# A change to a kernel

A Trainium2 kernel in raw Bass. Each change is traced through the code before it is run; then its result is given, and at the end why.

## The inputs

From the reference program:

~~~python
D_MODEL = 1024
BATCH = 1
SEQ = 1024
DEPTH = 2
D_MIX = D_MODEL
HEAD_DIM = 64
NSA_WIDTH = D_MIX // 2
CONV_WIDTH = D_MIX - NSA_WIDTH
N_HEADS = NSA_WIDTH // HEAD_DIM
N_KV = 2
GROUP = N_HEADS // N_KV
N_CONV_GROUPS = CONV_WIDTH // HEAD_DIM
KV_W = N_KV * HEAD_DIM
N_BRANCH = 3
ROT_DIM = HEAD_DIM // 4
ROPE_THETA = 500000.0
CMP_LEN = 32
CMP_STRIDE = 16
CMP_HIDDEN = 128
SEL_BLOCK = 64
N_SEL = 8
WINDOW = 512
Q_BLOCK = 64
CONV_K = 3
D_FF = 2816
EPS = 1e-6
N_IN = NSA_WIDTH + 6 * KV_W + N_HEADS * N_BRANCH + 3 * CONV_WIDTH
kernel_name = "hymba_nsa_shortconv_convffn_adaln"
_drawn_inputs = setup_inputs
def setup_inputs(seed: int = 0) -> dict:
    key = jax.random.key(seed)
    ks = jax.random.split(key, 24)
    f32 = jnp.float32
    def nrm(k, shape, scale):
        return jax.random.normal(k, shape, f32) * scale
    x = nrm(ks[0], (BATCH, SEQ, D_MODEL), 1.0)
    c = nrm(ks[1], (BATCH, D_MODEL), 1.0)
    offs = jax.random.randint(ks[2], (BATCH, 1), 0, 4096, dtype=jnp.int32)
    positions = (offs + jnp.arange(SEQ, dtype=jnp.int32)[None, :]).astype(jnp.int32)
    return {
        "x": x,
        "c": c,
        "positions": positions,
        "w_mod": nrm(ks[3], (DEPTH, D_MODEL, 6 * D_MODEL), 0.5 * D_MODEL ** -0.5),
        "b_mod": nrm(ks[4], (DEPTH, 6 * D_MODEL), 0.02),
        "norm1_g": 1.0 + nrm(ks[5], (DEPTH, D_MODEL), 0.02),
        "w_in": nrm(ks[6], (DEPTH, D_MODEL, N_IN), D_MODEL ** -0.5),
        "cmp_pe_k": nrm(ks[7], (DEPTH, CMP_LEN, HEAD_DIM), 0.1),
        "cmp_w1_k": nrm(ks[8], (DEPTH, CMP_LEN * HEAD_DIM, CMP_HIDDEN), (CMP_LEN * HEAD_DIM) ** -0.5),
        "cmp_w2_k": nrm(ks[9], (DEPTH, CMP_HIDDEN, HEAD_DIM), CMP_HIDDEN ** -0.5),
        "cmp_pe_v": nrm(ks[10], (DEPTH, CMP_LEN, HEAD_DIM), 0.1),
        "cmp_w1_v": nrm(ks[11], (DEPTH, CMP_LEN * HEAD_DIM, CMP_HIDDEN), (CMP_LEN * HEAD_DIM) ** -0.5),
        "cmp_w2_v": nrm(ks[12], (DEPTH, CMP_HIDDEN, HEAD_DIM), CMP_HIDDEN ** -0.5),
        "conv_w": nrm(ks[13], (DEPTH, CONV_K, CONV_WIDTH), CONV_K ** -0.5),
        "grp_g_attn": 1.0 + nrm(ks[14], (DEPTH, NSA_WIDTH), 0.02),
        "grp_g_conv": 1.0 + nrm(ks[15], (DEPTH, CONV_WIDTH), 0.02),
        "w_out": nrm(ks[16], (DEPTH, D_MIX, D_MODEL), D_MIX ** -0.5),
        "norm2_g": 1.0 + nrm(ks[17], (DEPTH, D_MODEL), 0.02),
        "ffn_up": nrm(ks[18], (DEPTH, D_MODEL, 2 * D_FF), D_MODEL ** -0.5),
        "ffn_conv": nrm(ks[19], (DEPTH, CONV_K, 2 * D_FF), CONV_K ** -0.5),
        "ffn_down": nrm(ks[20], (DEPTH, D_FF, D_MODEL), D_FF ** -0.5),
        "final_g": 1.0 + nrm(ks[21], (D_MODEL,), 0.02),
    }
def setup_inputs(seed=0):
    import zlib
    import numpy as np
    out = dict(_drawn_inputs(seed))
    spreads = {}
    factors = {'norm1_g': 4.631,
     'cmp_pe_k': 8.0,
     'grp_g_attn': 8.0,
     'grp_g_conv': 8.0,
     'norm2_g': 6.64,
     'final_g': 7.461,
     'cmp_pe_v': 2.969}
    for name, (base, spread) in spreads.items():
        noise = np.random.default_rng([zlib.crc32(name.encode()), seed]).standard_normal(out[name].shape)
        drawn = base * np.exp(spread * noise) if base else spread * noise
        out[name] = __import__('jax').numpy.asarray(drawn.astype(out[name].dtype))
    for name, factor in factors.items():
        out[name] = (out[name] * factor).astype(out[name].dtype)
    return out
~~~

## The kernel

This version passes the check below. Parts that the changes do not touch are left out, as marked.

~~~python
from contextlib import ExitStack
# ... lines 2 to 7 stand in the diff
ACT = mybir.ActivationFunctionType
AX = mybir.AxisListType.X
P = 128
D = 1024
KD = D // P
S = 1024
HS = 512
NT = S // P
DEPTH = 2
HD = 64
NH = 8
NKV = 2
# ... lines 20 to 26 stand in the diff
EPS = 1e-6
BIG = -1e30
SCALE = HD ** -0.5
ROUND = 1.5 * 2.0 ** 23
TWO_PI = 6.283185307179586
# ... lines 32 to 34 left out
NVG = 2 * P + 3 * NH
GATE = 2 * P
PB_MOD, P_N1, P_N2, P_GA, P_GC, P_CW, P_T2 = 0, 48, 56, 64, 68, 72, 84
P_T0, P_T1 = 128, 172
# ... lines 39 to 45 stand in the diff
GROUPS = 192
RING = 96
SQ_FIRST, SQ_LAYER = 8, 20
VEC_CONV = 88
VEC_LAYER = 440
class Chain:
    def __init__(self, eng, sem):
        self.eng, self.sem, self.base, self.k, self.stack = eng, sem, 0, 0, []
# ... lines 54 to 58 left out
    def enter(self, iv, per):
        self.stack.append((self.base, self.k, per))
        self.base, self.k = self.base + self.k + iv * per, 0
    def leave(self, n):
        base, k, per = self.stack.pop()
        assert self.k == per, f"{self.sem}: {self.k} increments in a body said to have {per}"
        self.base, self.k = base, k + n * per
# ... lines 66 to 83 left out
def build(nc, x, c, positions, w_mod, b_mod, norm1_g, w_in, cmp_pe_k, cmp_w1_k, cmp_w2_k, cmp_pe_v,
          cmp_w1_v, cmp_w2_v, conv_w, grp_g_attn, grp_g_conv, w_out, norm2_g, ffn_up, ffn_conv,
          ffn_down, final_g, k_f32, k_mask, out):
    with ExitStack() as ctx:
        def sb(name, shape, dt=F32):
            return ctx.enter_context(nc.sbuf_tensor(name, shape, dt))
        def sem(name):
# ... lines 91 to 96 stand in the diff
        kT = big[:, 4:7, :]
        vcT = big[:, 7, :]
        kvpe = big[:, 8:12, :]
        att = big[:, 8:12, :].rearrange("p a (b f) -> p (a b) f", b=2)
        mixc = big[:, 12:16, :]
        cc_s = big[:, 16, :]
        cprod = big[:, 17, :]
        probs = hT[:, 4:6, :]
        probsT = hT[:, 6, :].rearrange("p (r f) -> p r f", r=2)
# ... lines 106 to 115 stand in the diff
        sq = sb("sq", [P, 2, S])
        acc = sb("acc", [P, S])
        rt = sb("rt", [P, S])
        kf = sb("kf", [P, k_f32.shape[1]])
        kb = sb("kb", [P, k_mask.shape[1]], BF16)
        qs = sb("qs", [P, NC, P])
        prow = sb("prow", [P, 3, P])
        prm = sb("prm", [P, NPRM])
        mod = sb("mod", [P, 48])
        gsc = sb("gsc", [P, 2, KD])
# ... lines 126 to 173 left out
        w_in_sem = [sem(f"w_in{i}") for i in range(2)]
        half_done = [sem(f"half_done{i}") for i in range(2)]
        w_used = [sem(f"w_used{i}") for i in range(2)]
# ... lines 177 to 180 left out
        mod_done = sem("mod_done")
# ... lines 182 to 189 left out
        xn_ready = sem("xn_ready")
        h_ready = sem("h_ready")
# ... lines 192 to 231 left out
        att_normed = sem("att_normed")
        attT_done = sem("attT_done")
        attT_ready = sem("attT_ready")
        wo_added = sem("wo_added")
# ... lines 236 to 241 stand in the diff
        fin_turned = sem("fin_turned")
        fin_copied = [sem(f"fin_copied{i}") for i in range(2)]
        out_done = [sem(f"out_done{i}") for i in range(2)]
        mod_part = sem("mod_part")
# ... lines 246 to 248 left out
        block = ctx.enter_context(nc.Block())
        def apart(eng):
            eng.sem_inc(waited, 1)
        @block.sync
        def _(sp):
            def load_mod(l, m, n):
                for b in range(2):
                    sp.wait_ge(wm_used[b], n + 1)
                    sp.dma_start(wm[:, b, :, :], w_mod[l, b * HS:b * HS + HS, bass.ds(m * P, 2 * P)].rearrange(
                        "(k p) f -> p k f", p=P)).then_inc(wm_in[b], 16)
            def load_w(slot, n, w, l, col, row0=0, nk=KD):
                sp.wait_ge(w_used[slot], n + 1)
                src = w[l, row0:row0 + nk * P, bass.ds(col, P)].rearrange("(k p) f -> p k f", p=P)
                sp.dma_start(wr[:, slot, 0:4, :], src[:, 0:4, :]).then_inc(w_in_sem[slot], 16)
                sp.dma_start(wr[:, slot, 4:nk, :], src[:, 4:nk, :]).then_inc(w_in_sem[slot], 16)
            sp.dma_start(crow[0:8, :], c.rearrange("o (k f) -> (o k) f", f=P)).then_inc(const_in, 16)
            sp.dma_start(crow[8:16, :], final_g.rearrange("(k f) -> k f", f=P)).then_inc(const_in, 16)
            sp.dma_start(kf[:, :], k_f32).then_inc(const_in, 16)
# ... lines 267 to 275 left out
            with sp.Fori(0, DEPTH) as l:
# ... lines 277 to 292 left out
                ml, wl = l * M_LAYER + M_FIRST, l * W_LAYER
                with sp.Fori(0, 2) as t:
                    for s in range(2):
                        sp.wait_ge(w_used[s], wl + W_Q + t + 1)
                        for g in range(2):
                            sp.dma_start(wr[:, s, :, 64 * g:64 * g + 64],
                                         w_in[l, :, bass.ds((t * 2 + s) * HD + 256 * g, HD)].rearrange(
                                             "(k p) f -> p k f", p=P)).then_inc(w_in_sem[s], 16)
# ... lines 301 to 304 left out
                for n in range(8):
                    s, w1 = n % 2, (cmp_w1_k, cmp_w1_v)[n // 4]
                    sp.wait_ge(w_used[s], wl + W_C1 + n // 2 + 1)
                    for h in range(2):
                        sp.dma_start(wr[64 * h:64 * h + 64, s, :, :],
                                     w1[l, (n % 4) * 512:(n % 4) * 512 + 512, :].rearrange(
                                         "(t d) f -> d t f", d=HD)).then_inc(w_in_sem[s], 16)
                sp.dma_start(wv[:, :, 0:P], w_in[l, :, COL_VS:COL_VS + P].rearrange(
                    "(k p) f -> p k f", p=P)).then_inc(wv_in, 16)
                sp.dma_start(wv[:, :, P:NVG], w_in[l, :, COL_VW:COL_VW + NVG - P].rearrange(
                    "(k p) f -> p k f", p=P)).then_inc(wv_in, 16)
                with sp.Fori(0, 2) as t:
                    for n in range(6):
                        col = COL_CONV + (512, 1024, 0)[n % 3] + (n // 3) * P
                        load_w(n % 2, wl + t * 3 + (W_CV + n // 2), w_in, l, t * (2 * P) + col)
                        if n < 4:
                            load_mod(l, t * 8 + (32 + 2 * n), ml + t * 4 + (8 + n))
                with sp.Fori(0, 4) as t:
# ... lines 323 to 336 stand in the diff
                    sp.dma_start(out[0, bass.ds((t * 2 + s) * P, P), :], raw[:, s, :]).then_inc(out_done[s], 16)
            for s in range(2):
                sp.wait_ge(out_done[s], 16 * 4)
        @block.tensor
        def _(pe):
            for s in range(2):
                pe.sem_inc(w_used[s], 1)
            pe.sem_inc(prow_turned, 1)
            pe.sem_inc(mod_done, 1)
            pe.sem_inc(t_done, 1)
            pe.sem_inc(pv_done, 1)
            pe.sem_inc(cs_done, 1)
            def mod_pair(n, col0):
                pe.wait_ge(wm_used[1], n + 2)
                for s in range(2):
                    mm = pe.matmul(ps[:, 7, bass.ds(col0 + s, 1)], accm[:, s * P:s * P + P], ones[:, 0:1],
                                   start=True, stop=True)
                mm.then_inc(mod_done, 1)
            def gemm(slot, n, rhs, nk=KD, before=None, after=None):
                pe.wait_ge(w_in_sem[slot], (n + 1) * 32)
                for hf in range(2):
                    for k in range(nk):
                        if before is not None and hf == 0:
                            before(k)
                        mm = pe.matmul(ps[:, 2 * slot + hf, :], wr[:, slot, k, :],
                                       rhs(k)[:, hf * HS:hf * HS + HS], start=(k == 0), stop=(k == nk - 1))
                    mm.then_inc((half_done, w_used)[hf][slot], 1)
                    if after is not None:
                        after(hf)
            def sum_squares(n):
                pe.wait_ge(sq_added, n + 2)
                for hf in range(2):
                    mm = pe.matmul(ps[:, 4 + hf, :], ones, acc[:, hf * HS:hf * HS + HS], start=True, stop=True)
# ... lines 370 to 372 left out
            with pe.Fori(0, 4) as t:
                for s in range(2):
                    pe.wait_ge(x_in[s], t * 16 + 16)
                    pe.wait_ge(x_kept[s], t + 1)
                    for k in range(KD):
                        mm = pe.transpose(ps[:, 2 * s + k // 4, (k % 4) * P:(k % 4) * P + P],
# ... lines 379 to 382 left out
            def scores(l, i, c, j):
                g, window = j % 2, j // 2
                tiles = key_tiles(i, window)
                nk = len(tiles) * P
                lo, hi = 64 * g, 64 * g + 64
# ... lines 388 to 390 left out
                for b in range((nk + HS - 1) // HS):
# ... lines 392 to 404 left out
                    mm = pe.matmul(bank[:, 0:w], qs[lo:hi, 0, :],
# ... lines 406 to 408 left out
            def turn(l, i, c, j):
                tiles = key_tiles(i, j // 2)
                pe.wait_ge(p_ready, l * JOBS + c * 4 + (16 * i + j + 3))
                for group in range(n_groups(i)):
                    r, before = ring_of(i, j, group)
                    pe.wait_ge(pt_ready[r], l * RING + before(c) + 1)
                    for a in range(4 * group, min(4 * group + 4, len(tiles))):
                        mm = pe.transpose(ps[:, 4 + r, (a % 4) * P:(a % 4) * P + P],
                                          probs[:, j % 2, a * P:a * P + P], ident)
                    mm.then_inc(t_done, 1)
            def weigh(l, i, c, j):
# ... lines 420 to 422 left out
                for group in range(n_groups(i)):
                    r, before = ring_of(i, j, group)
                    pe.wait_ge(pt_ready[r], l * RING + before(c) + 2)
                    for a in range(4 * group, min(4 * group + 4, len(tiles))):
                        mm = pe.matmul(ps[:, 6 + window, bass.ds(c * HD + 256 * g, HD)],
# ... lines 428 to 431 left out
            with pe.Fori(0, DEPTH) as l:
                wl, ml = l * W_LAYER, l * M_LAYER + M_FIRST
# ... lines 434 to 476 left out
                for t in range(NT):
                    if t >= 4:
                        pe.wait_ge(v_copied, l * NT + (t - 3))
                    for k in range(KD):
                        mm = pe.matmul(ps[:, t % 4, 0:NVG], hT[:, k, t * P:t * P + P], wv[:, k, :],
# ... lines 482 to 485 left out
                for kv in range(2):
                    for g in range(2):
                        lhs, rhs = (w2[:, 0, :], hid[:, 0, g, :]) if kv == 0 else (hid[:, 1, g, :], w2[:, 1, :])
                        mm = pe.matmul(ps[64 * g:64 * g + 64, 4 + kv, 0:HD], lhs, rhs, start=True, stop=True)
# ... lines 490 to 493 left out
                with pe.Fori(0, 2) as t:
                    def compressed(p):
                        u, step = p // 3, p % 3
                        n = l * NT + t * 4 + u
                        if step == 0:
                            pe.wait_ge(qsc_ready, n + 1)
                            pe.wait_ge(oc_read, n + 1)
                            for cc in range(NC):
                                for g in range(2):
                                    mm = pe.matmul(ps[:, 4 + g, cc * HD:cc * HD + HD],
# ... lines 504 to 506 left out
                        elif step == 1:
                            pe.wait_ge(pc_ready, n + 1)
                            pe.wait_ge(selT_ready, n + 1)
                            for cc in range(NC):
                                mm = pe.transpose(ps[:, 6, cc * P:cc * P + P],
                                                  pc[:, cc, :, :].rearrange("p g n -> p (g n)"), ident)
                            mm.then_inc(pcT_done, 1)
                        else:
                            pe.wait_ge(pcT_ready, n + 1)
                            for cc in range(NC):
                                for g in range(2):
                                    mm = pe.matmul(ps[:, 4 + g, 256 + cc * HD:256 + cc * HD + HD],
# ... lines 519 to 525 left out
                    for n in range(6):
                        free, count = ((cv_prod, 1), (cv_out, 1), (cc_copied, 1), (cv_prod, 2),
# ... lines 528 to 554 left out
                for k in range(4):
# ... lines 556 to 558 left out
                    for i in range(NT):
                        if k == 0:
                            pe.wait_ge(att_normed, l * NT + (i + 1))
                        mm = pe.transpose(ps[:, 2 * s + i // 4, (i % 4) * P:(i % 4) * P + P],
                                          att[:, i, k * P:k * P + P], ident)
                    mm.then_inc(attT_done, 1)
                pe.wait_ge(attT_ready, l * 4 + 4)
                pe.wait_ge(mixc_ready, l * 4 + 4)
                apart(pe)
                with pe.Fori(0, 4) as t:
                    for s in range(2):
# ... lines 570 to 593 stand in the diff
                if t >= 2:
                    pe.wait_ge(fin_copied[s], t // 2)
                for k in range(KD):
                    if t == 0:
                        pe.wait_ge(fin_ready, k + 1)
                    mm = pe.transpose(ps[:, 2 * s + k // 4, (k % 4) * P:(k % 4) * P + P],
                                      hT[:, k, t * P:t * P + P], ident)
                mm.then_inc(fin_turned, 1)
        @block.scalar
        def _(act):
            act.sem_inc(x_kept[0], 1)
            act.sem_inc(pj_copied, 3)
            act.sem_inc(p_ready, 2)
            act.sem_inc(pt_ready[1], 1)
            def slot(s):
                return ps[:, 2 * s:2 * s + 2, :].rearrange("p b f -> p (b f)")
            def square(src, s, n, ready=None):
                if ready is not None:
                    act.wait_ge(*ready)
                act.wait_ge(sq_added, n + 1)
                apart(act)
                act.activation(sq[:, s, :], src, ACT.Square).then_inc(sq_ready, 1)
# ... lines 616 to 626 stand in the diff
                act.wait_ge(x_turned, t * 2 + 1)
                act.activation(xT[:, :, bass.ds(t * 2 * P, P)],
                               slot(0).rearrange("p (k f) -> p k f", f=P), ACT.Copy).then_inc(x_kept[0], 1)
            act.wait_ge(angle_ready, 2)
# ... lines 631 to 634 left out
            for k in range(KD):
                square(xT[:, k, :], k % 2, k)
            def softmax(l, i, c, j):
                g, window = j % 2, j // 2
                nk = len(key_tiles(i, window)) * P
# ... lines 640 to 644 left out
                act.activation(probs[:, g, 0:nk], slot(g)[:, 0:nk], ACT.Exp, bias=smax[:, g, 1:2], scale=SCALE,
                               accum_out=ssum[:, i % 2, window, bass.ds(c + 4 * g, 1)]).then_inc(p_ready, 1)
            def keep_turned(l, i, c, j):
                for group in range(n_groups(i)):
                    r, _ = ring_of(i, j, group)
                    if r == 1:
                        w = (min(4 * group + 4, len(key_tiles(i, j // 2))) - 4 * group) * P
                        after = groups_through(i, c, j) - n_groups(i) + group + 1
                        act.wait_ge(t_done, l * GROUPS + after + 1)
                        act.wait_ge(pv_done, l * JOBS + c * 4 + (16 * i + j + 1))
                        act.activation(probsT[:, 1, 0:w], ps[:, 5, 0:w], ACT.Copy).then_inc(pt_ready[1], 1)
# ... lines 656 to 662 stand in the diff
                        if rope is not None and hf == 0:
                            act.wait_ge(rope_done, l * 14 + rope * 2 + 1)
                        act.activation(dst[:, hf * HS:hf * HS + HS], ps[:, 2 * s + hf, :],
                                       ACT.Copy).then_inc(pj_copied, 1)
                with act.Fori(0, 2) as t:
                    for s in range(2):
                        copy_chunk(s, wl + W_Q + t, t * 2 + s, raw[:, s, :], t * 2 + s - 1 if s else t * 2)
                for n, rope in enumerate((4, None, 5, 6)):
                    copy_chunk(n % 2, wl + W_K + n // 2, 4 + n, vcT if n == 1 else raw[:, n % 2, :], rope)
                for kv in range(2):
                    act.wait_ge(w_used[1], wl + W_C1 + 2 * kv + 2 + 1)
                    act.activation(hidt[:, :, 0:NCMP], ps[:, 2 * kv:2 * kv + 2, 0:NCMP], ACT.Exp,
                                   scale=-1.0).then_inc(hid_exp, 1)
                    act.wait_ge(hid_ready, l * 2 + kv + 1)
                for t in range(NT):
                    act.wait_ge(v_done, l * NT + (t + 1))
                    act.activation(gate[:, t, :], ps[:, t % 4, GATE:NVG], ACT.Exp, scale=-1.0).then_inc(gate_exp, 1)
                    act.activation(vals[:, t, :], ps[:, t % 4, 0:GATE], ACT.Copy).then_inc(v_copied, 1)
                with act.Fori(0, 2) as t:
                    for p in range(12):
                        n, m = p // 2, p // 2 // 3
                        mm = l * 4 + t * 2 + m
                        if p % 2:
                            if n % 3 == 0:
                                act.wait_ge(w_used[n % 2], wl + t * 3 + (W_CV + n // 2 + 2))
                                act.wait_ge(cv_prod, mm + 1)
                                act.activation(cc_s, slot(n % 2), ACT.Copy).then_inc(cc_copied, 1)
                            elif n % 3 == 1:
                                act.wait_ge(cv_prod, mm + 2)
                                apart(act)
                                act.activation(mixc[:, bass.ds(t * 2 + m, 1), :].rearrange("p a f -> p (a f)"),
                                               cprod, ACT.Identity,
                                               scale=prm[:, bass.ds(t * 2 + (P_CW + 8 + m), 1)]).then_inc(cv_tap, 1)
# ... lines 696 to 729 left out
                for k in range(4):
                    act.wait_ge(attT_done, l * 4 + (k + 1))
                    act.activation(hT[:, k, :], slot(k % 2), ACT.Identity,
                                   scale=prm[:, P_GA + k:P_GA + k + 1]).then_inc(attT_ready, 1)
                with act.Fori(0, 4) as t:
                    for s in range(2):
# ... lines 736 to 758 stand in the diff
                if t >= 2:
                    act.wait_ge(out_done[0], 16 * (t // 2))
                act.activation(raw[:, 0, :], slot(0), ACT.Copy).then_inc(fin_copied[0], 1)
        @block.gpsimd
        def _(pool):
            pool.sem_inc(sq_added, 2)
# ... lines 765 to 773 stand in the diff
                    steps = [(w, w, cact[:, 2, 4 * b:4 * b + 4].unsqueeze(2).to_broadcast([P, 4, 2 * P]), ALU.mult),
                             (w[:, 0:2, :], w[:, 0:2, :], w[:, 2:4, :], ALU.add)]
                    if b == 0:
                        steps += [(accm[:, :], w[:, 0, :], w[:, 1, :], ALU.add)]
                    else:
                        steps += [(w[:, 0, :], w[:, 0, :], w[:, 1, :], ALU.add),
                                  (accm[:, :], accm[:, :], w[:, 0, :], ALU.add)]
                    for dst, in0, in1, op in steps[:-1]:
                        summed.inc(pool.tensor_tensor(dst, in0, in1, op))
                        summed.wait()
                    if b == 1:
                        pool.wait_ge(wm_used[0], n + 2)
                    dst, in0, in1, op = steps[-1]
                    ins = pool.tensor_tensor(dst, in0, in1, op)
                    ins.then_inc(wm_used[b], 1)
# ... lines 789 to 793 left out
            def add(s, n, zeros):
                pool.wait_ge(sq_ready, n + 1)
                pool.wait_ge(sq_added, n + 2)
                pool.wait_ge(acc_zero, zeros)
                pool.tensor_tensor(acc[:, :], acc[:, :], sq[:, s, :], ALU.add).then_inc(sq_added, 1)
# ... lines 799 to 806 left out
            with pool.Fori(0, DEPTH) as l:
                summed.enter(l, 5 * M_LAYER)
                sl, z, ml = l * SQ_LAYER + SQ_FIRST, l * 3, l * M_LAYER + M_FIRST
# ... lines 810 to 814 left out
                with pool.Fori(0, 2) as t:
                    summed.enter(t, 5 * 4)
                    for p in range(12):
                        if p % 3 == 0:
# ... lines 819 to 822 left out
                            pool.tensor_copy(qs[:, :, :], qT[:, :, bass.ds(u * P, P)]).then_inc(qsc_ready, 1)
# ... lines 824 to 829 left out
                apart(pool)
                with pool.Fori(0, NT) as i:
                    with pool.Fori(0, NC) as cc:
                        pool.wait_ge(s_done, l * JOBS + i * 16 + cc * 4 + 1)
                        pool.tensor_copy(qs[:, 0, :], qT[:, bass.ds(cc, 1), bass.ds(i * P, P)].rearrange(
                            "p a f -> p (a f)")).then_inc(qs_ready, 1)
                zero(z + 2)
                with pool.Fori(0, 4) as t:
# ... lines 838 to 849 stand in the diff
            dve.sem_inc(x_kept[1], 1)
            dve.sem_inc(rope_done, 1)
            dve.sem_inc(cv_prod, 1)
            dve.sem_inc(cv_out, 1)
            dve.sem_inc(oc_read, 1)
            dve.sem_inc(selT_ready, 1)
            dve.sem_inc(pt_ready[0], 1)
            dve.sem_inc(o_read, 1)
            dve.sem_inc(s_done, 1)
# ... lines 859 to 864 stand in the diff
                v.inc(ins)
                v.wait()
            def slot(s):
                return ps[:, 2 * s:2 * s + 2, :].rearrange("p b f -> p (b f)")
            def at(t3, k):
                return t3[:, bass.ds(k, 1), :].rearrange("p a f -> p (a f)")
            def inverse_rms(n, count):
                dve.wait_ge(ss_done, n + 1)
                dve.tensor_scalar(rt[:, :], ps[:, 4:6, :].rearrange("p b f -> p (b f)"), 1.0 / count, EPS,
                                  ALU.mult, ALU.add).then_inc(ms_ready, 1)
# ... lines 875 to 885 left out
            dve.tensor_tensor(cact[:, 2, :], cst[:, 0:8], cact[:, 0, :], ALU.mult).then_inc(cact_ready, 1)
            with dve.Fori(0, 4) as t:
                dve.wait_ge(x_turned, t * 2 + 2)
                dve.tensor_copy(xT[:, :, bass.ds((t * 2 + 1) * P, P)],
                                slot(1).rearrange("p (k f) -> p k f", f=P)).then_inc(x_kept[1], 1)
# ... lines 891 to 903 left out
            def row_max(l, i, c, j):
                g = j % 2
                nk = len(key_tiles(i, j // 2)) * P
# ... lines 907 to 909 left out
            def keep_turned(l, i, c, j):
                for group in range(n_groups(i)):
                    r, _ = ring_of(i, j, group)
# ... lines 913 to 938 left out
            with dve.Fori(0, DEPTH) as l:
                v.enter(l, VEC_LAYER)
                wl, ml = l * W_LAYER, l * M_LAYER + M_FIRST
# ... lines 942 to 1108 left out
                dve.tensor_scalar(ssq[:, 1, :], ssq[:, 0, :], 1.0 / 512, EPS, ALU.mult, ALU.add).then_inc(att_ms, 1)
                dve.wait_ge(att_rms, l + 1)
                own(dve.reciprocal(ssq[:, 0, :], ssq[:, 1, :]))
                for i in range(NT):
                    dve.tensor_scalar(att[:, i, :], att[:, i, :], ssq[:, 0, i:i + 1], None,
                                      ALU.mult).then_inc(att_normed, 1)
                with dve.Fori(0, 4) as t:
                    for s in range(2):
                        dve.wait_ge(w_used[s], wl + W_WO + t + 2)
                        xd = at(xT, t * 2 + s)
# ... lines 1119 to 1127 stand in the diff
                        for s in range(2):
                            dve.wait_ge(u_tap, l * (2 * NF) + t * 2 + (2 * f0 + s + 1))
                            for back, tap0 in ((1, P_T1), (2, P_T0)):
                                ins = dve.scalar_tensor_tensor(
                                    out=raw[:, s, back:S], in0=slot(s)[:, 0:S - back],
                                    scalar=prm[:, bass.ds(t + (tap0 + f0 + NF * s), 1)],
                                    in1=raw[:, s, back:S], op0=ALU.mult, op1=ALU.add)
                                if back == 1:
                                    own(ins)
# ... lines 1137 to 1152 stand in the diff
                dve.scalar_tensor_tensor(out=hT[:, k, :], in0=xT[:, k, :], scalar=cst[:, 8 + k:9 + k],
                                         in1=rt[:, :], op0=ALU.mult, op1=ALU.mult).then_inc(fin_ready, 1)
            for t in range(1, NT, 2):
                dve.wait_ge(fin_turned, t + 1)
                if t >= 2:
                    dve.wait_ge(out_done[1], 16 * (t // 2))
                dve.tensor_copy(raw[:, 1, :], slot(1)).then_inc(fin_copied[1], 1)
def shape_constants():
# ... lines 1161 to 1164 left out
    rope = np.zeros((P, P), f32)
# ... lines 1166 to 1211 left out
~~~

## The check

Each version is built for the chip and then run in the instruction-level simulator with its race detector on. The run must end, and the outputs must be finite and agree with the reference within bounds. A version can fail by a data race, a semaphore race, a deadlock, NaN or inf, wrong values, a read of memory that it has not written, or a refusal by the build. The simulator fills memory that was never written with NaN and refuses most reads of bytes that still belong to an earlier tile. The race detector takes semaphore waits and drains, with what follows from them, as order. Queue order serves between TensorE's matmuls and transposes, except in the row-tile case below; on another engine it does not order a compute instruction's write after an earlier compute instruction's read, whatever the distance. It also counts as data races, when nothing orders them, two engines on one PSUM bank and 32-partition quadrant, reads included; two matmuls from different row tiles of one tiling mode into one bank and quadrant; and two Pool instructions in which different Q7 cores both read or both write the same 16 partitions, the cores being counted from each operand's start partition. A wait on an engine's compute instruction covers its earlier compute instructions. Most reads of SBUF or PSUM bytes last written under another tensor's name are refused, padding included.

## Change 1, to the kernel above

~~~diff
--- before.py
+++ after.py
@@ -2,6 +2,7 @@
 import concourse.bass as bass
 from concourse import mybir
 F32 = mybir.dt.float32
+F32R = mybir.dt.float32r
 BF16 = mybir.dt.bfloat16
 I32 = mybir.dt.int32
 ALU = mybir.AluOpType
@@ -20,7 +21,7 @@
 NC = NH // NKV
 DFF = 2816
 NF = DFF // P
-ROUNDS = ((0, 8), (8, 7), (15, 7))
+ROUNDS = ((0, 4), (4, 4), (8, 4), (12, 4), (16, 3), (19, 3))
 NCMP = 63
 NBLK = 16
 NSEL = 8
@@ -39,7 +40,10 @@
 P_PEK, P_PEV = 216, 248
 NPRM = 280
 W_LAYER = 52
-W_Q, W_K, W_C1, W_CV, W_WO, W_UP = 0, 2, 4, 8, 14, (18, 30, 41)
+W_Q, W_K, W_C1, W_CV, W_WO, W_FF = 0, 2, 4, 8, 14, 18
+W_ROUND = tuple(sum(nf + 2 for _, nf in ROUNDS[:r]) for r in range(len(ROUNDS)))
+W_FFN = W_LAYER - W_FF
+ADDED = KD * len(ROUNDS)
 M_LAYER = 24
 M_FIRST = 8
 JOBS = NT * NC * 4
@@ -91,6 +95,16 @@
             return ctx.enter_context(nc.semaphore(name))
         ps = ctx.enter_context(nc.psum_tensor("ps", [P, 8, HS], F32))
         xT = sb("xT", [P, KD, S])
+        with ExitStack() as over:
+            def split(name, shape):
+                return over.enter_context(nc.sbuf_tensor(name, shape, F32R))
+            h_lo = split("h_lo", [P, KD, S])
+            y_hi = split("y_hi", [P, 4, S])
+            y_lo = split("y_lo", [P, 4, S])
+            h_hi = split("h_hi", [P, KD, S])
+            w_hi = split("w_hi", [P, 2, S])
+            split("tables", [P, 2, S])
+            w_lo = split("w_lo", [P, 2, S])
         hT = sb("hT", [P, KD, S])
         big = sb("big", [P, 20, S])
         qT = big[:, 0:4, :]
@@ -106,10 +120,9 @@
         wv = big[:, 15:18, :].rearrange("p a f -> p (a f)")[:, 0:KD * NVG].rearrange(
             "p (k f) -> p k f", k=KD)
         vals = big[:, 6:8, :].rearrange("p a (b f) -> p (a b) f", f=2 * P)
-        ycat = big[:, 0:8, :]
         cosT, sinT = big[:, 18, :], big[:, 19, :]
+        wr = sb("wr", [P, 2, KD, P])
         gate = sb("gate", [P, NT, 3 * NH])
-        wr = sb("wr", [P, 2, KD, P])
         wm = sb("wm", [P, 2, KD // 2, 2 * P])
         accm = sb("accm", [P, 2 * P])
         raw = sb("raw", [P, 2, S])
@@ -236,6 +249,12 @@
         u_tap = sem("u_tap")
         u_ready = sem("u_ready")
         silu_ready = sem("silu_ready")
+        w_high = [sem(f"w_high{i}") for i in range(2)]
+        w_split = [sem(f"w_split{i}") for i in range(2)]
+        h_high = sem("h_high")
+        prod_ready = sem("prod_ready")
+        y_high = sem("y_high")
+        dn_done = sem("dn_done")
         y_ready = sem("y_ready")
         dn_added = sem("dn_added")
         fin_ready = sem("fin_ready")
@@ -323,14 +342,20 @@
                     for s in range(2):
                         load_w(s, wl + W_WO + t, w_out, l, (t * 2 + s) * P)
                 for r, (f0, nf) in enumerate(ROUNDS):
+                    w0 = wl + W_FF + W_ROUND[r]
                     with sp.Fori(0, nf) as t:
                         for s in range(2):
-                            load_w(s, wl + W_UP[r] + t, ffn_up, l, t * P + (f0 * P + s * DFF))
-                    with sp.Fori(0, 4) as t:
+                            load_w(s, w0 + t, ffn_up, l, t * P + (f0 * P + s * DFF))
+                        if r < 2:
+                            load_mod(l * -1 + 1, t * 2 + 8 * r, ml + 16 + 4 * r + t)
+                    with sp.Fori(0, 2) as t:
                         for s in range(2):
-                            load_w(s, wl + W_UP[r] + nf + t, ffn_down, l, (t * 2 + s) * P, f0 * P, nf)
-                            if r == len(ROUNDS) - 1:
-                                load_mod(l * -1 + 1, t * 4 + 2 * s, ml + 16 + t * 2 + s)
+                            sp.wait_ge(w_used[s], w0 + nf + t + 1)
+                            src = ffn_down[l, f0 * P:f0 * P + nf * P, bass.ds((t * 2 + s) * (2 * P), 2 * P)].rearrange(
+                                "(k p) f -> p k f", p=P)
+                            dst = wr[:, s, :, :].rearrange("p (k b) f -> p k (b f)", b=2)
+                            sp.dma_start(dst[:, 0:2, :], src[:, 0:2, :]).then_inc(w_in_sem[s], 16)
+                            sp.dma_start(dst[:, 2:nf, :], src[:, 2:nf, :]).then_inc(w_in_sem[s], 16)
             with sp.Fori(0, 4) as t:
                 for s in range(2):
                     sp.wait_ge(fin_copied[s], t + 1)
@@ -570,24 +595,61 @@
                         pe.wait_ge(wo_added, l * 8 + t * 2 + (s + 1))
                         gemm(s, wl + W_WO + t, lambda k: hT[:, k, :] if k < 4 else mixc[:, k - 4, :])
                 sum_squares(l * SQ_LAYER + SQ_FIRST + 12)
+                def three(out, w, k, cols, hi, lo, first, last):
+                    for m, (a, b) in enumerate(((w_hi, hi), (w_hi, lo), (w_lo, hi))):
+                        mm = pe.matmul(out, a[:, w, k:k + P], b[:, cols], start=first and m == 0,
+                                       stop=last and m == 2)
+                    return mm
+                def up(r, t, pair):
+                    f0, nf = ROUNDS[r]
+                    for s in range(2):
+                        pe.wait_ge(w_split[s], l * W_FFN + t + (W_ROUND[r] + 1))
+                        pe.wait_ge(u_ready, l * (2 * NF) + t * 2 + (2 * f0 + s + 1))
+                        if s == 1 and r > 0:
+                            pe.wait_ge(dn_added, l * ADDED + (KD * r + 2))
+                        for hf in range(2):
+                            cols = slice(hf * HS, hf * HS + HS)
+                            for k in range(KD):
+                                if s == 0 and hf == 0 and r == 0 and isinstance(t, int):
+                                    pe.wait_ge(h_ready, l * 16 + (8 + k + 1))
+                                mm = three(ps[:, 2 * s + hf, :], s, k * P, cols, h_hi[:, k, :], h_lo[:, k, :],
+                                           k == 0, k == KD - 1)
+                            if hf == 1:
+                                mm.then_inc(w_used[s], 1)
+                            elif s == 0 and pair is not None:
+                                mod_pair(ml + 16 + pair, pair * 2)
+                def down(r, t, s):
+                    f0, nf = ROUNDS[r]
+                    first = isinstance(t, int) and t == 0 and s == 0
+                    pe.wait_ge(w_split[s], l * W_FFN + t + (W_ROUND[r] + nf + 1))
+                    groups = [(k, b) for ks in (range(nf - 1), (nf - 1,)) for b in range(2) for k in ks]
+                    for k, b in groups:
+                        if k == 0:
+                            if first:
+                                pe.wait_ge(u_ready, l * (2 * NF) + (2 * (f0 + nf) + b + 1))
+                            else:
+                                pe.wait_ge(dn_added, l * ADDED + t * 4 + (KD * r + 2 * s + b + 1))
+                        if first and k == nf - 1 and b == 0:
+                            pe.wait_ge(y_ready, l * NF + (f0 + nf + 1))
+                        for hf in range(2):
+                            mm = three(ps[:, 2 * b + hf, :], s, (2 * k + b) * P, slice(hf * HS, hf * HS + HS),
+                                       y_hi[:, k, :], y_lo[:, k, :], k == 0, k == nf - 1)
+                        if k == nf - 1:
+                            mm.then_inc((dn_done, w_used[s])[b], 1)
                 for r, (f0, nf) in enumerate(ROUNDS):
-                    pe.wait_ge(dn_added, l * 24 + (8 * r + 2))
+                    pe.wait_ge(dn_added, l * ADDED + (KD * r + (1 if r else 2)))
                     apart(pe)
-                    with pe.Fori(0, nf) as t:
+                    if r == 0 or r == 2:
+                        up(r, 0, 7 if r == 2 else None)
+                        with pe.Fori(1, nf) as t:
+                            up(r, t, t - 1 if r == 0 else None)
+                    else:
+                        with pe.Fori(0, nf) as t:
+                            up(r, t, t + 3 if r == 1 else None)
+                    pe.wait_ge(y_ready, l * NF + (f0 + nf))
+                    for t in range(2):
                         for s in range(2):
-                            pe.wait_ge(u_ready, l * (2 * NF) + t * 2 + (2 * f0 + s + 1))
-                            gemm(s, wl + W_UP[r] + t, lambda k: hT[:, k, :],
-                                 before=(lambda k: pe.wait_ge(h_ready, l * 16 + (8 + k + 1)))
-                                 if s == 0 and r == 0 else None)
-                    pe.wait_ge(u_ready, l * (2 * NF) + (2 * (f0 + nf) + 2))
-                    pe.wait_ge(y_ready, l * NF + (f0 + nf + 1))
-                    apart(pe)
-                    with pe.Fori(0, 4) as t:
-                        for s in range(2):
-                            pe.wait_ge(dn_added, l * 24 + t * 2 + (8 * r + s + 1))
-                            gemm(s, wl + W_UP[r] + nf + t, lambda k: ycat[:, k, :], nk=nf)
-                            if r == len(ROUNDS) - 1:
-                                mod_pair(ml + 16 + t * 2 + s, t * 4 + 2 * s)
+                            down(r, t, s)
             sum_squares(DEPTH * SQ_LAYER + SQ_FIRST)
             for t in range(NT):
                 s = t % 2
@@ -616,11 +678,11 @@
             def root(n):
                 act.wait_ge(ms_ready, n + 1)
                 act.activation(rt[:, :], rt[:, :], ACT.Sqrt).then_inc(rms_ready, 1)
-            def shift(n, mod0):
+            def shift(n, mod0, dst, done):
                 for k in range(KD):
                     act.wait_ge(xn_ready, n + (k + 1))
-                    act.activation(hT[:, k, :], hT[:, k, :], ACT.Identity,
-                                   bias=mod[:, mod0 + k:mod0 + k + 1]).then_inc(h_ready, 1)
+                    act.activation(dst[:, k, :], hT[:, k, :], ACT.Identity,
+                                   bias=mod[:, mod0 + k:mod0 + k + 1]).then_inc(done, 1)
             act.wait_ge(cst_ready, 1)
             act.activation(cact[:, 0, :], cst[:, 0:8], ACT.Exp, scale=-1.0).then_inc(c_exp, 1)
             with act.Fori(0, 4) as t:
@@ -656,7 +718,7 @@
             with act.Fori(0, DEPTH) as l:
                 wl, sl = l * W_LAYER, l * SQ_LAYER + SQ_FIRST
                 root(l * 3)
-                shift(l * 16, 0)
+                shift(l * 16, 0, hT, h_ready)
                 def copy_chunk(s, n, chunk, dst, rope):
                     for hf in range(2):
                         act.wait_ge((half_done, w_used)[hf][s], n + 1 + hf)
@@ -736,23 +798,46 @@
                         square(xT[:, bass.ds(t * 2 + s, 1), :].rearrange("p a f -> p (a f)"), s,
                                sl + 4 + t * 2 + s, (wo_added, l * 8 + t * 2 + (s + 3)))
                 root(l * 3 + 2)
-                shift(l * 16 + 8, 24)
+                def high_weights(s, n, width=S):
+                    act.wait_ge(w_in_sem[s], (wl + W_FF + n + 1) * 32)
+                    apart(act)
+                    act.activation(w_hi[:, s, 0:width], wr[:, s, :, :].rearrange("p k f -> p (k f)")[:, 0:width],
+                                   ACT.Copy).then_inc(w_high[s], 1)
+                for s in range(2):
+                    high_weights(s, 0)
+                shift(l * 16 + 8, 24, h_hi, h_high)
                 act.wait_ge(sq_added, sl + 12 + 2)
                 for r, (f0, nf) in enumerate(ROUNDS):
-                    with act.Fori(0, nf) as t:
+                    last = r == len(ROUNDS) - 1
+                    w0 = W_ROUND[r]
+                    def up(t, width):
                         for s in range(2):
                             if s == 0:
-                                act.wait_ge(y_ready, l * NF + t + (f0 + 1))
-                            act.wait_ge(w_used[s], wl + W_UP[r] + t + 2)
+                                act.wait_ge(prod_ready, l * NF + t + (f0 + 1))
+                            act.wait_ge(w_used[s], wl + t + (W_FF + w0 + 2))
                             apart(act)
                             act.activation(raw[:, s, :], slot(s), ACT.Identity,
                                            scale=prm[:, bass.ds(t + (P_T2 + f0 + NF * s), 1)]).then_inc(u_tap, 1)
+                            high_weights(s, t + (w0 + 1), width)
                         act.wait_ge(u_ready, l * (2 * NF) + t * 2 + (2 * f0 + 1 + 2))
+                        act.wait_ge(y_ready, l * NF + t + (f0 + 1))
+                        apart(act)
                         act.activation(sq[:, 0, :], raw[:, 0, :], ACT.Silu).then_inc(silu_ready, 1)
-                with act.Fori(0, 4) as t:
-                    for s in range(2):
-                        square(xT[:, bass.ds(t * 2 + s, 1), :].rearrange("p a f -> p (a f)"), s,
-                               sl + 12 + t * 2 + s, (dn_added, l * 24 + t * 2 + (16 + s + 3)))
+                        act.wait_ge(prod_ready, l * NF + t + (f0 + 2))
+                        apart(act)
+                        act.activation(y_hi[:, bass.ds(t, 1), :].rearrange("p a f -> p (a f)"), sq[:, 0, :],
+                                       ACT.Copy).then_inc(y_high, 1)
+                    with act.Fori(0, nf - 1) as t:
+                        up(t, S)
+                    up(nf - 1, nf * 2 * P)
+                    for t in range(2):
+                        for s in range(2):
+                            if not (last and t == 1):
+                                high_weights(s, w0 + nf + t + 1, S if t else nf * 2 * P)
+                            if last:
+                                for b in range(2):
+                                    m = 4 * t + 2 * s + b
+                                    square(xT[:, m, :], b, sl + 12 + m, (dn_added, l * ADDED + (KD * r + m + 3)))
             root(DEPTH * 3)
             for t in range(0, NT, 2):
                 act.wait_ge(fin_turned, t + 1)
@@ -765,9 +850,10 @@
             for b in range(2):
                 pool.sem_inc(wm_used[b], 1)
             summed = Chain(pool, mod_part)
-            def mod_products(n):
-                pool.wait_ge(mod_done, n + 1)
-                for b in range(2):
+            def mod_products(n, halves=(0, 1)):
+                if 0 in halves:
+                    pool.wait_ge(mod_done, n + 1)
+                for b in halves:
                     pool.wait_ge(wm_in[b], n * 16 + 16)
                     apart(pool)
                     w = wm[:, b, :, :]
@@ -838,12 +924,38 @@
                     for s in range(2):
                         add(s, sl + 4 + t * 2 + s, z + 3)
                 zero(z + 3)
-                with pool.Fori(0, 4) as t:
-                    summed.enter(t, 10)
-                    for s in range(2):
-                        mod_products(ml + 16 + t * 2 + s)
-                        add(s, sl + 12 + t * 2 + s, z + 4)
-                    summed.leave(4)
+                def low(out, whole, high, ready, count, done):
+                    pool.wait_ge(ready, count)
+                    apart(pool)
+                    pool.tensor_tensor(out, whole, high, ALU.subtract).then_inc(done, 1)
+                def low_weights(s, n, width=S):
+                    low(w_lo[:, s, 0:width], wr[:, s, :, :].rearrange("p k f -> p (k f)")[:, 0:width],
+                        w_hi[:, s, 0:width],
+                        w_high[s], l * W_FFN + n + 1, w_split[s])
+                for s in range(2):
+                    low_weights(s, 0)
+                for r, (f0, nf) in enumerate(ROUNDS):
+                    last = r == len(ROUNDS) - 1
+                    def up(t, width):
+                        for s in range(2):
+                            if r < 2:
+                                mod_products(ml + 16 + 4 * r + t, (s,))
+                            low_weights(s, t + (W_ROUND[r] + 1), width)
+                        low(y_lo[:, bass.ds(t, 1), :].rearrange("p a f -> p (a f)"), sq[:, 0, :],
+                            y_hi[:, bass.ds(t, 1), :].rearrange("p a f -> p (a f)"),
+                            y_high, l * NF + t + (f0 + 1), y_ready)
+                    with pool.Fori(0, nf - 1) as t:
+                        summed.enter(t, 5 if r < 2 else 0)
+                        up(t, S)
+                        summed.leave(nf - 1)
+                    up(nf - 1, nf * 2 * P)
+                    for t in range(2):
+                        for s in range(2):
+                            if not (last and t == 1):
+                                low_weights(s, W_ROUND[r] + nf + t + 1, S if t else nf * 2 * P)
+                            if last:
+                                for b in range(2):
+                                    add(b, sl + 12 + 4 * t + 2 * s + b, z + 4)
                 summed.leave(DEPTH)
         @block.vector
         def _(dve):
@@ -859,6 +971,7 @@
             dve.sem_inc(wo_added, 2)
             dve.sem_inc(u_ready, 2)
             dve.sem_inc(y_ready, 1)
+            dve.sem_inc(prod_ready, 1)
             dve.sem_inc(dn_added, 2)
             v = Chain(dve, vec)
             def own(ins):
@@ -1119,9 +1232,17 @@
                         dve.scalar_tensor_tensor(out=xd, in0=slot(s), scalar=mod[:, bass.ds(t * 2 + (16 + s), 1)],
                                                  in1=xd, op0=ALU.mult, op1=ALU.add).then_inc(wo_added, 1)
                 inverse_rms(l * 3 + 2, D)
+                def low_input(k):
+                    dve.wait_ge(h_high, l * KD + k + 1)
+                    dve.wait_ge(xn_ready, l * 16 + (8 + k + 1))
+                    dve.scalar_tensor_tensor(out=h_lo[:, k, :], in0=hT[:, k, :], scalar=mod[:, 24 + k:25 + k],
+                                             in1=h_hi[:, k, :], op0=ALU.add, op1=ALU.subtract).then_inc(h_ready, 1)
                 for k in range(KD):
                     dve.scalar_tensor_tensor(out=hT[:, k, :], in0=xT[:, k, :], scalar=gsc[:, 1, k:k + 1],
                                              in1=rt[:, :], op0=ALU.mult, op1=ALU.mult).then_inc(xn_ready, 1)
+                    if k:
+                        low_input(k - 1)
+                low_input(KD - 1)
                 for r, (f0, nf) in enumerate(ROUNDS):
                     with dve.Fori(0, nf) as t:
                         v.enter(t, 2)
@@ -1137,16 +1258,20 @@
                             ins.then_inc(u_ready, 1)
                         dve.wait_ge(silu_ready, l * NF + t + (f0 + 1))
                         dve.wait_ge(u_ready, l * (2 * NF) + t * 2 + (2 * f0 + 2 + 2))
-                        dve.tensor_tensor(at(ycat, t), sq[:, 0, :], raw[:, 1, :], ALU.mult).then_inc(y_ready, 1)
+                        dve.tensor_tensor(sq[:, 0, :], sq[:, 0, :], raw[:, 1, :], ALU.mult).then_inc(prod_ready, 1)
                         v.leave(nf)
-                    with dve.Fori(0, 4) as t:
+                    with dve.Fori(0, 2) as t:
                         for s in range(2):
-                            dve.wait_ge(w_used[s], wl + W_UP[r] + nf + t + 2)
-                            dve.wait_ge(dn_added, l * 24 + (8 * r + 2))
-                            xd = at(xT, t * 2 + s)
-                            dve.scalar_tensor_tensor(out=xd, in0=slot(s),
-                                                     scalar=mod[:, bass.ds(t * 2 + (40 + s), 1)],
-                                                     in1=xd, op0=ALU.mult, op1=ALU.add).then_inc(dn_added, 1)
+                            for b in range(2):
+                                if b == 0:
+                                    dve.wait_ge(dn_done, l * (ADDED // 2) + t * 2 + (KD // 2 * r + s + 1))
+                                else:
+                                    dve.wait_ge(w_used[s], wl + t + (W_FF + W_ROUND[r] + nf + 2))
+                                dve.wait_ge(dn_added, l * ADDED + (KD * r + 2))
+                                xd = at(xT, t * 4 + (2 * s + b))
+                                dve.scalar_tensor_tensor(out=xd, in0=slot(b),
+                                                         scalar=mod[:, bass.ds(t * 4 + (40 + 2 * s + b), 1)],
+                                                         in1=xd, op0=ALU.mult, op1=ALU.add).then_inc(dn_added, 1)
                 v.leave(DEPTH)
             inverse_rms(DEPTH * 3, D)
             for k in range(KD):
~~~

### Trace

1. Hunks in order.
 - F32R is added. ROUNDS becomes six rounds (4,4,4,4,3,3). W_FF, W_ROUND, W_FFN and ADDED=48 replace W_UP.
 - h_lo, y_hi, y_lo, h_hi, w_hi, tables and w_lo are allocated and released, then hT, big and wr follow; gate moves behind wr.
 - New semaphores are w_high, w_split, h_high, prod_ready, y_high and dn_done.
 - SP: load_mod moves to rounds 0 and 1; a down load is 256 columns wide.
 - PE: three matmuls per product; up/down use banks 0-3, mod_pair uses bank 7.
 - ACT: writes w_hi, h_hi and y_hi. Pool: writes w_lo and y_lo, with split mod_products. DVE: writes h_lo, puts the product into sq[0], and makes 8 xT additions a round.

2. Overlay, in KiB from the end of xT. h_lo is 0-32, y_hi 32-48, y_lo 48-64, h_hi 64-96, w_hi 96-104, tables 104-112, w_lo 112-120. After release hT is 0-32, big 32-112, wr 112-120. So h_lo lies on hT, y_hi on big[0:4], y_lo on big[4:8], h_hi on big[8:16], w_hi on big[16:18] and w_lo on wr. cosT/sinT (big[18:20]) lie under "tables", which nobody writes. Both in-place subtractions use identical element positions.

3. Names. Does a reader see bytes last written under another name? ACT and Pool read `wr` after the DMA wrote it as wr; PE reads `w_lo` after Pool wrote it. Widths: nf=3 gives 768, and the highest column read is (2*2+1)*128+128=768. DVE reads `hT[:, k]` before writing `h_lo[:, k]`. Layer 1 rewrites hT from xT. The printed big[8:18] users (kvpe, att, mixc, cc_s, cprod, wv) are per-layer data; some of their writers are left out.

4. Block counts. sum(nf+2)=22+12=34 and 18+34=52=W_LAYER. w_high per slot: block 0 ahead of the rounds, W_ROUND+1..+nf in up, then nf+1 and nf+2, the final one skipped: 34. `w_split[s], l*W_FFN+t+(W_ROUND[r]+1)` matches block t. Each load is two DMAs of 16, so the wait at 32 per block needs both in full.

5. Can ACT overwrite w_hi[s] while PE or Pool reads it? high_weights waits w_in_sem; SP issued that load after `w_used[s]` reached n+1, with one initial increment, so n blocks are used. PE used them after w_split, which Pool gave after reading w_hi and wr. The same chain protects w_lo from the next DMA.

6. Up and PSUM. u_ready starts at 2. Round 0 t=0: thresholds 1 and 2, already there. At t=2, s=1 the threshold is 6 = 2+4, the release of slot 1 from t=1. After a down round, slot 0 is last read by addition 7 of 8, giving 2+8r-1=8r+1, the wait ahead of the round; s=1 waits 8r+2. At r=0 the wait is l*48+2.

7. Down. First block: b=0 waits u_ready 2(f0+nf)+1 and b=1 one more, the last releases of slots 0 and 1. Later, m=4t+2s+b waits 8r+m+1, which is addition m-2 on the same slot. For m=2 this is 8r+3=2+8r+1. `y_ready` f0+nf covers all but the last y because of its initial 1; f0+nf+1 comes before k=nf-1. Interleaved b groups sit in different banks, so start on one does not clear the other, as the Trainium skill's PSUM page describes zero regions. dn_done gives 4 a round, 24 a layer = ADDED//2; DVE's b=1 wait on w_used is nf+t+2 plus base, matching the block.

8. sq[0]. Silu waits y_ready f0+t+1, so Pool has read the previous product; y_high puts ACT's own read before that. DVE multiplies after silu_ready. ACT waits prod_ready f0+t+2 before y_hi, and Pool waits y_high. raw[1] is rewritten only after prod_ready f0+t+1. The final squares wait dn_added 40+m+3, which follows y_ready through PE.

9. Could y_ready or h_ready, now incremented from two engines, be ambiguous? y_ready's initial increment is DVE's. Pool's first needs y_high, which ACT reaches only past `y_ready >= 1`; so they are ordered. h_ready: DVE's eight follow h_high, issued by ACT after its own eight; ACT's layer 1 increments follow xn_ready from DVE.

10. h_lo and h_hi. ACT writes h_hi[k] after xn_ready, which DVE gives after the w_out products have been consumed, so mixc is no longer read. low_input waits h_high k+1 and xn_ready. PE waits h_ready 8+k+1 for each k in the peeled t=0. At the next layer, wv and attention writes over h_hi/w_hi come after waits on layer 1 w_used or on data derived from the finished xT.

11. Modulation. SP and Pool process pairs 4r+t for r=0,1: 0..7, column m=8r+2t. PE: round 0 t=1..3 gives 0,1,2; round 1 gives 3..6; round 2 t=0 gives 7. The column in bank 7 is pair*2. Pool's chain: 3*5+5=20 a round, 40 for eight pairs, equal to the old 4*10. accm: half 0 waits mod_done n+1; PE waits wm_used[1] n+2.

12. Deadlock? Pool trip t waits for pair t-1, which PE does in up(0,t) after the first half of slot 0. That PE block needs w_split[0] of block t, from Pool trip t-1. SP trip t issues load_w(t) before load_mod(t), and the latter needs only Pool's mod work of trip t-1, whose low_weights(0,t) uses load_w(t). At round 1 t=0, Pool needs pair 3 from PE up(1,0), whose weights were split at the end of round 0. In the last round, high_weights(0) needs down(0,0), and squares 0 and 1 need its two additions, neither needing later ACT work. No cycle forms.

13. Legality. The F32R operands are written as F32R by ACT, Pool and DVE; both matmul operands are F32R with 512 columns into one bank. Pool touches SBUF only, from partition 0. The down view "(k b) f -> k (b f)" gives [P,4,256], and columns (t*2+s)*256 cover 1024. The Trainium skill does not give the rounding of F32R writes; with hi plus lo, three products keep the leading error small.

14. The first candidates for failure were the overlay and the two-engine increments, and no fault survives. The riskiest new access is Pool's in-place w_lo write over wr beside the next DMA, closed by `sp.wait_ge(w_used[s], ...)` after PE's wait on w_split. Residual doubt lies in omitted lines and in how the builder treats F32R and released tensors. The forecast is a pass.

Verdict before the run: it passes the check (chance of passing: 80 in 100).

### Result

The version deadlocked.

~~~text
DeadlockException: Deadlock detected!
simulate(): machine quiescent with 5 timeline(s) still parked — deadlock:
  Core 0: PE waits for ACT, ACT waits for PE.
  The program has branches, so an instruction said to be still to come may never run.
  Core 0: PE is stuck at I-14298 (FusedRegOps, just before kernel.py:471): pj_copied (Sem138) is 19 and must be >= 20. ACT I-6995 (Activation, kernel.py:727) adds 1 on each pass of its loop, and ACT is stuck in that loop at I-14453; 11 more instructions would add to it.
  Core 0: ACT is stuck at I-14453 (FusedRegOps, just before kernel.py:727): half_done0 (Sem117) is 19 and must be >= 53. PE I-1437 (Matmult, kernel.py:386) adds 1 on each pass of its loop, and PE is stuck in that loop at I-14298; 10 more instructions would add to it.
  Core 0: SP is stuck at I-14163 (FusedRegOps, just before kernel.py:276): wm_used0 (Sem123) is 34 and must be >= 35. PL I-9530 (TensorTensor, kernel.py:873) adds 1 on each pass of its loop, and PL is stuck in that loop at I-14615; 8 more instructions would add to it.
  Core 0: DVE is stuck at I-14675 (FusedRegOps, just before kernel.py:1070): pj_copied (Sem138) is 19 and must be >= 20. ACT I-6995 (Activation, kernel.py:727) adds 1 on each pass of its loop, and ACT is stuck in that loop at I-14453; 11 more instructions would add to it.
  Core 0: PL is stuck at I-14615 (FusedRegOps, just before kernel.py:868): mod_done (Sem127) is 33 and must be >= 34. PE I-1481 (Matmult, kernel.py:377) adds 1 on each pass of its loop, and PE is stuck in that loop at I-14298; 12 more instructions would add to it.
~~~

## Trying a fix

ACT is parked at `act.wait_ge((half_done, w_used)[hf][s], n + 1 + hf)` for layer 1's first query block: n = 52, hf = 0, so `half_done0` must reach 53. It is 19. `gemm` adds one to `half_done[slot]` per block; the change replaces it in the FFN by `up` and `down`, which add only to `w_used[s]`. Per slot, 18 blocks precede the FFN, so 18 + 1 = 19; the missing 34 are exactly `W_FFN`. Without ACT's copy `pj_copied` stays at 3 + 16 = 19. PE and DVE wait for 20, Pool waits for PE's `mod_done`, and SP for Pool's `wm_used0`. Step 4 checked 52 only for other counters. Each FFN block must again add one to its `half_done`. Rebasing the wait in `copy_chunk` could leave left-out users of the 52-block count wrong.

~~~diff
--- before.py
+++ after.py
@@ -615,7 +615,6 @@
                                 mm = three(ps[:, 2 * s + hf, :], s, k * P, cols, h_hi[:, k, :], h_lo[:, k, :],
                                            k == 0, k == KD - 1)
-                            if hf == 1:
-                                mm.then_inc(w_used[s], 1)
-                            elif s == 0 and pair is not None:
+                            mm.then_inc((half_done, w_used)[hf][s], 1)
+                            if hf == 0 and s == 0 and pair is not None:
                                 mod_pair(ml + 16 + pair, pair * 2)
                 def down(r, t, s):
@@ -635,4 +634,6 @@
                             mm = three(ps[:, 2 * b + hf, :], s, (2 * k + b) * P, slice(hf * HS, hf * HS + HS),
                                        y_hi[:, k, :], y_lo[:, k, :], k == 0, k == nf - 1)
+                            if k == nf - 1 and b == 0 and hf == 0:
+                                mm.then_inc(half_done[s], 1)
                         if k == nf - 1:
                             mm.then_inc((dn_done, w_used[s])[b], 1)
~~~

The 22 `up` blocks and 12 `down` blocks per slot now restore 34 increments, so `half_done` is 52 after a layer and reaches 53 with the next query block. Each increment sits on a matmul that carried none. All come from PE, and the next block's increments on a slot still follow ACT's copies. The remaining risk is what the deadlock hid in layer 1: left-out readers of bytes last written under the overlay names, or wrong values. A pass is more likely than not. Chance of passing: 77 in 100.

The patched version passed the check.

The run confirms that the restored `half_done` count cures the fault and that nothing else fails in this check; the patched version was not run on a chip. It adds no wait and gives up no part of the change. "add only to `w_used[s]`" is false for `down`: `(dn_done, w_used)[b]` raises `dn_done` too. "must again" is too strong: lower thresholds would serve the printed waits. That each of the 18 earlier blocks raises `half_done`, and the doubt about other users, rest on left-out lines; the message's count of 19 bears out the 18.

## Why change 1 failed

A wait for at least a count works only if its threshold counts increments that the program really makes. `copy_chunk` uses one n, containing `l * W_LAYER`, for both semaphores of `(half_done, w_used)[hf][s]`. That was sound before the change because every feed-forward block also ran through `gemm`, which raised both. The rule comes from the code and the message. A chip would hang as well (not run): the Trainium skill's page on debugging hangs names unsatisfiable semaphore waits as a cause.

The trace in hindsight. Step 4 is where the count was needed. It matched 18 + 34 to the 52 of `W_LAYER` and checked the feed-forward blocks against `w_high` and `w_split`, and step 7 checked `w_used`, but no step counted `half_done`. Step 1 did not note that removing the feed-forward `gemm` calls removed its increments too. Step 12 then wrote "No cycle forms" after following only the feed-forward rounds and modulation. It never entered layer 1's projections, and that statement was false. Step 14's "no fault survives" was false for the same reason, and the fault was not in the places where it put its residual doubt.

The printed code was enough to raise the alarm. Even if every block before `W_FF` signals in both layers, a slot of `half_done` ends at 36, so the unchanged wait in `copy_chunk` could never be met in layer 1.

To carry over. When a change replaces calls to a helper that increments several semaphores, list every semaphore the helper raised and recount each one's total per loop pass against all its waits, unchanged ones in the next layer included.
